# A change to a kernel

A Trainium2 kernel in raw Bass. Each change is traced through the code before it is run; then its result is given, and at the end why.

## The inputs

From the reference program:

~~~python
D_MODEL = 2048
BATCH = 1
SEQ = 512
DEPTH = 1
DEC_BATCH = 1
DEC_SEQ = 64
PAST_LEN = 256
CHUNK = 64
RMS_EPS = 1e-6
ROPE_BASE = 10000.0
MIX_WIDTH = D_MODEL
RET_WIDTH = MIX_WIDTH // 2
RET_HEADS = 8
RET_DV = RET_WIDTH // RET_HEADS
RET_DK = RET_DV
MLSTM_WIDTH = MIX_WIDTH - RET_WIDTH
MLSTM_HEADS = 4
MLSTM_DV = MLSTM_WIDTH // MLSTM_HEADS
MLSTM_DK = MLSTM_DV // 2
IN_SIZES = (RET_HEADS * RET_DK, RET_HEADS * RET_DK, RET_WIDTH, RET_WIDTH,
            MLSTM_HEADS * MLSTM_DK, MLSTM_HEADS * MLSTM_DK, MLSTM_WIDTH, MLSTM_WIDTH,
            MLSTM_HEADS, MLSTM_HEADS)
IN_COLS = sum(IN_SIZES)
PEER_HEADS = 8
PEER_QDIM = 256
N_KEYS = 128
N_EXPERTS = N_KEYS * N_KEYS
PEER_TOPK = 16
EXPERT_BLOCK = 128
PLE_DIM = 256
kernel_name = 'hymba_retention_mlstm_peer_stream_step'
_drawn_inputs = setup_inputs
def setup_inputs(seed: int = 0) -> dict:
    key = jax.random.key(seed)
    ks = jax.random.split(key, 32)
    def nrm(k, shape, scale):
        return scale * jax.random.normal(k, shape, jnp.float32)
    b_gates = jnp.concatenate([
        nrm(ks[10], (DEPTH, MLSTM_HEADS), 0.1),
        jnp.linspace(3.0, 6.0, MLSTM_HEADS, dtype=jnp.float32)[None, :] + nrm(ks[11], (DEPTH, MLSTM_HEADS), 0.1)],
        axis=-1)
    return {
        'x_prompt': nrm(ks[0], (BATCH, SEQ, D_MODEL), 1.0),
        'x_sample': nrm(ks[1], (DEC_BATCH, DEC_SEQ, D_MODEL), 1.0),
        'p_prompt': nrm(ks[2], (DEPTH, BATCH, SEQ, PLE_DIM), 1.0),
        'p_sample': nrm(ks[3], (DEPTH, DEC_BATCH, DEC_SEQ, PLE_DIM), 1.0),
        'state_ret': nrm(ks[4], (DEPTH, DEC_BATCH, RET_HEADS, RET_DK, RET_DV), 1.0),
        'state_mlstm_C': nrm(ks[5], (DEPTH, DEC_BATCH, MLSTM_HEADS, MLSTM_DK, MLSTM_DV), 0.5),
        'state_mlstm_n': nrm(ks[6], (DEPTH, DEC_BATCH, MLSTM_HEADS, MLSTM_DK), 0.5),
        'state_mlstm_m': nrm(ks[7], (DEPTH, DEC_BATCH, MLSTM_HEADS), 1.0),
        'g_mix': 1.0 + nrm(ks[8], (DEPTH, D_MODEL), 0.05),
        'w_in': nrm(ks[9], (DEPTH, D_MODEL, IN_COLS), D_MODEL ** -0.5),
        'b_gates': b_gates,
        'g_ret': 1.0 + nrm(ks[12], (DEPTH, RET_WIDTH), 0.05),
        'g_mlstm': 1.0 + nrm(ks[13], (DEPTH, MLSTM_WIDTH), 0.05),
        'w_out': nrm(ks[14], (DEPTH, MIX_WIDTH, D_MODEL), MIX_WIDTH ** -0.5),
        'g_ffn': 1.0 + nrm(ks[15], (DEPTH, D_MODEL), 0.05),
        'w_peer_q': nrm(ks[16], (DEPTH, D_MODEL, PEER_HEADS * PEER_QDIM), D_MODEL ** -0.5),
        'peer_keys1': nrm(ks[17], (DEPTH, N_KEYS, PEER_QDIM // 2), (PEER_QDIM // 2) ** -0.5),
        'peer_keys2': nrm(ks[18], (DEPTH, N_KEYS, PEER_QDIM // 2), (PEER_QDIM // 2) ** -0.5),
        'peer_u': nrm(ks[19], (DEPTH, N_EXPERTS, D_MODEL), D_MODEL ** -0.5),
        'peer_v': nrm(ks[20], (DEPTH, N_EXPERTS, D_MODEL), 0.5),
        'g_ple': 1.0 + nrm(ks[21], (DEPTH, D_MODEL), 0.05),
        'w_ple_gate': nrm(ks[22], (DEPTH, D_MODEL, D_MODEL), D_MODEL ** -0.5),
        'w_ple_proj': nrm(ks[23], (DEPTH, PLE_DIM, D_MODEL), PLE_DIM ** -0.5),
        'g_final': 1.0 + nrm(ks[24], (D_MODEL,), 0.05),
    }
def setup_inputs(seed=0):
    import zlib
    import numpy as np
    out = dict(_drawn_inputs(seed))
    spreads = {}
    factors = {'g_ple': 6.676}
    for name, (base, spread) in spreads.items():
        noise = np.random.default_rng([zlib.crc32(name.encode()), seed]).standard_normal(out[name].shape)
        drawn = base * np.exp(spread * noise) if base else spread * noise
        out[name] = __import__('jax').numpy.asarray(drawn.astype(out[name].dtype))
    for name, factor in factors.items():
        out[name] = (out[name] * factor).astype(out[name].dtype)
    return out
~~~

## The kernel

This version passes the check below. Parts that the changes do not touch are left out, as marked.

~~~python
# ... lines 1 to 3 stand in the diff
from concourse import mybir
F32 = mybir.dt.float32
U32 = mybir.dt.uint32
ALU = mybir.AluOpType
ACT = mybir.ActivationFunctionType
AX_X = mybir.AxisListType.X
P = 128
D = 2048
KT = D // P
PROMPT, SAMPLE = 512, 64
NB = PROMPT // P + 1
SB = NB - 1
PAST = 256
EPS = 1e-6
RH, RD = 8, 128
MH, MK, MV = 4, 128, 256
# ... lines 20 to 27 left out
GROUPS = [[0], [1, 2], [3, SB]]
MAXB = 2
WQ = 4
KQ = KT // WQ
CG = 512
ZG = ZC // CG
DG = D // CG
G_RV, G_MK, G_MV, G_RG, G_MO = 6, 8, 10, 10, 12
IN_COL = [CG * i for i in range(6)] + [4 * RW + CG * i for i in range(4)] + [3 * RW, 3 * RW + CG] + [6 * RW, 6 * RW + CG]
EH, NKEY, TOPK = 8, 128, 16
HH = 2 * EH
NPICK = EH * TOPK
PAIRS = 4
PP = NPICK // PAIRS
PLE = 256
PK = PLE // P
GRP = 8
DEEP = 4
LAG = 12
ROWS = [NPICK // 2 if t == SB else NPICK for t in range(NB)]
ROW0 = [sum(ROWS[:t]) for t in range(NB)]
# ... lines 49 to 57 stand in the diff
    return in_at(g, ZG) + 1 + CHAIN_AT[g][1] * x
def q_at(g, x):
    return out_at(g, DG) + CHAIN_AT[g][1] * x
# ... lines 61 to 67 stand in the diff
NC = sum(n * w for _, n, w in PAIR_ROWS)
LOWEST = -3.0e38
FAR = 1.0e30
# ... lines 71 to 77 stand in the diff
def constants():
    inv = np.float32(10000.0) ** (-np.arange(HALF, dtype=np.float32) / np.float32(HALF))
    pos = np.concatenate([np.arange(PROMPT), PAST + np.arange(SAMPLE), PAST + np.arange(SAMPLE)]).astype(np.float32)
    ang = (pos[:, None] * inv[None, :]).astype(np.float32)
    rope = np.stack([np.cos(ang), np.sin(ang)], 1).astype(np.float32)
    rope = rope.reshape(NB, P, RD).transpose(1, 0, 2).reshape(P, NB * RD)
    i = np.arange(P)
# ... lines 85 to 91 stand in the diff
        down = np.where(i[:, None] < n, np.exp(-(i[:, None] + 1.0) * LOG_GAMMA[None, :]), 0.0) * RD ** -0.5
        gam += [up, down]
    misc = np.concatenate([far, np.eye(P), keep, fold, iota] + gam + [np.ones((P, 1)), rope], 1)
    return {"c_misc": misc.astype(np.float32)}
class Order:
    def __init__(self, nc, eng, name):
        self.eng, self.sem, self.n = eng, nc.alloc_semaphore(name), 0
    def did(self, ins):
        self.n += 1
        ins.then_inc(self.sem, 1)
    def wait(self):
        self.eng.wait_ge(self.sem, self.n)
class Beside:
    def __init__(self, program):
        self.program, self.at = program, -1e9
# ... lines 107 to 112 left out
    def finish(self):
        self.upto(1e9)
def braid(*programs):
    live = [[-1e9, i, p] for i, p in enumerate(programs)]
    while live:
        first = min(live, key=lambda x: (x[0], x[1]))
        yield first[0]
        try:
            first[0] = max(first[0], next(first[2]))
# ... lines 122 to 142 stand in the diff
    def __init__(self):
        self.use0, self.mm0, self.mm_after = {}, {}, []
        mm = 0
        order = []
        for g, grp in enumerate(GROUPS):
# ... lines 148 to 151 left out
        for what, g, groups, per in order:
# ... lines 153 to 156 left out
    def end(self, what, g):
        groups = ZG if what == "in" else DG
        return self.mm_after[self.use0[what, g] + groups - 1]
# ... lines 160 to 163 left out
        for what, g in [("mix", 0), ("ffn", 0), ("mix", 1), ("ffn", 1), ("ple", 0), ("mix", 2), ("ffn", 2),
                        ("ple", 1), ("ple", 2)]:
# ... lines 166 to 174 left out
    return sum(len(x) for x in GROUPS[:g])
def embed_base(e):
    return sum(len(x) for x in EMBEDS[:e])
# ... lines 178 to 182 left out
def build(nc, a, out):
    with ExitStack() as ctx:
        def sb(name, shape, dt=F32):
            return ctx.enter_context(nc.sbuf_tensor(name, shape, dt))
        def sem(name):
            return nc.alloc_semaphore(name)
        ring = sb("ring", [P, 8, D])
        arena = sb("arena", [P, 2 * D + 10240 + 2 * D])
        cx = sb("cx", [P, D])
        W = sb("W", [P, KT, CG])
        actT = sb("actT", [P, KT, MAXB * P])
        misc = sb("misc", [P, NMISC])
        keysT = sb("keysT", [P, 2 * NKEY])
        eidx = sb("eidx", [P, 4, NPICK], U32)
        gate = sb("gate", [P, 4, NPICK])
# ... lines 198 to 210 left out
        gel = sb("gel", [P, DEEP, GRP])
        wts = sb("wts", [P, DEEP, GRP])
        hss, hms, hrt, hrd = (sb(x, [P, RH + MH]) for x in ("hss", "hms", "hrt", "hrd"))
        dens = sb("dens", [P, 4, MH])
# ... lines 215 to 224 stand in the diff
        def hslot(t):
            at = (0, B0, B0 + D, 0, D)[t]
            return arena[:, at:at + D]
        def z(g, j, c0, c1):
# ... lines 229 to 233 left out
        def eslot(t):
            return (0, 1, 2, 3, 0)[t]
# ... lines 236 to 267 left out
        def q_parts(g):
# ... lines 269 to 272 left out
            sc = arena[:, big:big + HH * n * P].rearrange("p (x t) -> p x t", x=HH)
            big += HH * n * P
            return qT, sc, big, small
        def pick_parts(g):
            _, _, big, small = q_parts(g)
# ... lines 278 to 283 left out
        wp = X[:, 0:2 * D].rearrange("p (k d) -> p k d", k=PK)
        ybuf = X[:, 3 * D:4 * D]
        third = X[:, 2 * D:3 * D].rearrange("p (k t) -> p k t", k=KT)
        pin = ybuf[:, 0:3 * PLE].rearrange("p (b c) -> p b c", b=3)
# ... lines 288 to 293 stand in the diff
        mprev = stat[0:MH, 100:100 + NB]
        kept = stat[0:MH, 106:108]
        fin_at = {}
        for e, ts in enumerate(EMBEDS):
# ... lines 298 to 311 left out
        mm = sem("products")
        z_taken, rg_taken, added, q_taken, scored, s_taken, sc_free = (
# ... lines 314 to 317 left out
        g_mm, g_b, g_tr, g_row, r_dve, r_act, r_mm, r_cols = (
            sem("g_" + x) for x in ("mm", "biased", "turned", "rows", "rdve", "ract", "rmm", "cols"))
        roped, tq, te, ps_r, s_r, po_r, pu_r, su, o_c, sq_r, ms_r, rt_r, rd_r, or_n = (
            sem("r_" + x) for x in ("roped", "turned", "te", "scores", "masked", "out", "upd", "s_new", "out_c", "sq",
                                    "mean", "root", "inv", "normed"))
        tm, te_m, mxb, qh, th, te_h, wk, dwx, dwe, ps_m, s_m, po_m, pu_a, pu_b, cu_a, cu, sq_m, ms_m, rt_m, rd_m, om_c = (
            sem("l_" + x) for x in ("turned", "te", "max_bcast", "qhat", "turned_h", "te_h", "wkey", "dw_x", "dw", "scores",
                                    "masked", "out", "upd_a", "upd_b", "c_new_a", "c_new", "sq", "mean", "root", "inv", "out_c"))
        sgd, ob_r, ob_m, pt_r, pt_m, mc_r, mc_m = (
# ... lines 327 to 334 stand in the diff
            sem("e_" + x) for x in ("p_in", "wp_in", "p_turned", "p_copied", "sigmoid", "proj", "scaled", "added"))
        gf_in, f_sq, f_ms, f_rt, f_rs, y_ready, y_out = (
            sem("y_" + x) for x in ("gain_in", "squared", "mean", "rooted", "inverted", "ready", "out"))
        dve_o, act_o = Order(nc, nc.vector, "dve_order"), Order(nc, nc.scalar, "act_order")
        def load_w(sp, w, what, g, after_first=None):
            wv = w.rearrange("(k p) c -> p k c", p=P)
            for i in range(ZG if what == "in" else DG):
                U = prod.use0[what, g] + i
                c0 = IN_COL[i] if what == "in" else i * CG
# ... lines 344 to 383 left out
        def sp_embed(sp, e):
            ts, n, base = EMBEDS[e], len(EMBEDS[e]), embed_base(e)
            if e == 0:
# ... lines 387 to 394 stand in the diff
                if t < SB:
                    sp.dma_start(pin[:, j, :], a["p_prompt"][0, 0, t * P:(t + 1) * P, :]).then_inc(p_in, 16)
                else:
                    for c in range(2):
                        sp.dma_start(pin[c * SAMPLE:(c + 1) * SAMPLE, j, :], a["p_sample"][0, 0]).then_inc(p_in, 16)
# ... lines 400 to 403 left out
            load_w(sp, a["w_ple_gate"][0], "ple", e)
# ... lines 405 to 410 stand in the diff
            sp_chain(sp, 0)
# ... lines 412 to 417 stand in the diff
            sp.wait_ge(c_out, 16 * 2 + 32)
            sp.wait_ge(n_out, 32)
            sp.wait_ge(m_out, 32)
            sp.wait_ge(y_out, 16 * NB)
# ... lines 422 to 447 stand in the diff
                ins = pe.transpose(bank(dst_bank)[:, x * P:(x + 1) * P], src[:, k * P:(k + 1) * P], ident)
            ins.then_inc(n_tr, 1)
        def act_turned(act, what, g, q, j, n, gain, src_bank):
            act.wait_ge(n_tr, counts.quarter0[what, g] + q * n + j + 1)
# ... lines 452 to 462 left out
        def pe_product(pe, what, g, n, lhs, room, at, side=None, after=None):
# ... lines 464 to 677 left out
        def pe_scores(pe, g):
# ... lines 679 to 692 left out
            for i in range(DG):
                U = prod.use0["q", g] + i
                for q in range(WQ):
# ... lines 696 to 700 left out
                    for c in range(4):
# ... lines 702 to 707 left out
                        if q == WQ - 1:
                            ins.then_inc(mm, 1)
                    if q < WQ - 1:
                        ins.then_inc(used[q], 1)
                    if i == 0 and q == 1:
                        pe_h_turn(pe, g, DG - 1)
# ... lines 714 to 719 stand in the diff
                pe.wait_ge(q_taken, (2 + e) * HH)
                pe.wait_ge(s_taken, (2 + e) * HH)
            if e:
                pe.wait_ge(e_sig, DG * base)
                pe.wait_ge(e_mul, DG * base)
            pe.wait_ge(p_in, 16 * (base + n + (1 if ts[-1] == SB else 0)))
            for k in range(PK):
                for j in range(n):
# ... lines 728 to 734 stand in the diff
                ins.then_inc(f_mm, 1)
# ... lines 736 to 765 left out
        def tensor(pe):
# ... lines 767 to 775 left out
            for g in range(len(GROUPS)):
                if g == 1:
                    pe.wait_ge(q_taken, HH)
                    pe.wait_ge(s_taken, HH)
                if g == 2:
                    pe_embed(pe, 0)
                    pe.wait_ge(e_sig, DG)
                    pe.wait_ge(e_mul, DG)
# ... lines 784 to 789 stand in the diff
            yield at(x)
            act.activation(junk, src, ACT.Square, accum_out=ncol(i, 0)).then_inc(n_sq, 1)
# ... lines 792 to 794 left out
        def act_in(act, g):
            grp, n, b0 = GROUPS[g], len(GROUPS[g]), blocks_before(g)
# ... lines 797 to 961 left out
        def act_sample_states(act):
            for f in range(2):
                yield in_at(2, 7.5 + f)
                act.wait_ge(s_out, 32 + 16 * (f + 1))
                act.dma_start(v_S(2)[:, 4 * f:4 * f + 4, :], a["state_ret"][0, 0, 4 * f:4 * f + 4].rearrange("h k v -> k h v")).then_inc(sS_in, 16)
            yield in_at(2, G_RG + 0.25 + 2.2)
            act.wait_ge(c_out, 16 * 3)
            act.dma_start(v_C(2), a["state_mlstm_C"][0, 0].rearrange("h k v -> k h v")).then_inc(sC_in, 16)
# ... lines 970 to 994 left out
        def act_scores(act, g):
            grp, n, b0 = GROUPS[g], len(GROUPS[g]), blocks_before(g)
            fresh = n * P - (SAMPLE if SB in grp else 0)
            qT, sc, _, _ = q_parts(g)
            parts = pick_parts(g)
            junk = X[:, 8192:10240]
# ... lines 1001 to 1010 stand in the diff
            def scores():
                for q in range(DG):
                    yield out_at(g, q + 1.6) if q < DG - 1 else q_at(g, 0.55)
                    turned(q)
                    if q == DG - 1:
                        act.wait_ge(added, DG * (b0 + n))
                        for j, t in enumerate(grp):
                            if j:
                                act.wait_ge(n_sq, counts.stat["ffn", g, j])
                            yield from act_rs(act, counts.stat["ffn", g, j], hslot(t), junk, lambda x: q_at(g, x), 0.6 + 0.1 * j)
                for i in range(DG):
                    done = HH * g + 4 * i
                    yield q_at(g, i + 1)
                    for c in range(4):
                        act.wait_ge(mm, prod.mm0["q", g] + 4 * i + (c | 1) + 1)
                        if i:
                            act.wait_ge(scored, done - 4 + c + 1)
                        src = bank(2 * (i % 2) + c // 2)[:, c % 2 * MAXB * P:c % 2 * MAXB * P + fresh]
                        if SB in grp:
                            act.copy(qT[:, c, fresh:n * P], src[:, fresh - SAMPLE:fresh])
                        act.copy(qT[:, c, 0:fresh], src).then_inc(q_taken, 1)
                    yield q_at(g, i + 1.4)
                    if i == 0:
                        act.wait_ge(n_rs, counts.stat["ffn", g, n - 1] + 1)
                    for c in range(4):
                        x = done + c
                        act.wait_ge(scored, done + (c | 1) + 1)
                        for j in range(n):
                            at = c % 2 * MAXB * P + j * P
# ... lines 1040 to 1049 stand in the diff
                return embed_at(e, x)
            yield at(0)
            if e < 2:
                for t in GROUPS[e + 1]:
                    act.wait_ge(picked[t], PAIRS)
            act.wait_ge(n_sq, counts.stat["ple", e, 0])
# ... lines 1056 to 1062 stand in the diff
                    act_turned(act, "ple", e, q, j, n, 2, q if ts[-1] == SB else (q * n + j) % 6)
            for j, t in enumerate(ts):
# ... lines 1065 to 1102 left out
        def act_finals(act):
            yield in_at(2, 4)
            act.wait_ge(r_dve, 3 * 3)
            with nc.allow_non_contiguous_dma(reason="four numbers"):
                act.dma_start(out["m_prompt"][0].rearrange("o h -> h o"), kept[:, 0:1]).then_inc(m_out, 16)
                act.dma_start(out["m_sample"][0].rearrange("o h -> h o"), kept[:, 1:2]).then_inc(m_out, 16)
# ... lines 1109 to 1122 left out
        def scalar(act):
# ... lines 1124 to 1137 left out
            act.copy(gT[:, :, :].rearrange("p i k -> p (i k)"), bank(7)[:, 0:4 * KT]).then_inc(g_c, 1)
            act.wait_ge(g_c, 1)
            act.wait_ge(k_t, 1)
# ... lines 1141 to 1147 stand in the diff
                return in_at(g, x)
            for j, t in enumerate(grp):
                i = counts.stat["mix", g, j]
                yield from dve_rs(dve, i, at, 0.07)
                dve.wait_ge(n_rs, i + 1)
                gam = M_GAM + (2 * RH if t == SB else 0)
                dve.tensor_scalar(rsg[:, j, :], misc[:, gam:gam + 2 * RH], rs_of("mix", g, j), None, ALU.mult).then_inc(rsg_r, 1)
# ... lines 1155 to 1161 left out
        def dve_rows(dve, g):
            grp, n, b0 = GROUPS[g], len(GROUPS[g]), blocks_before(g)
# ... lines 1164 to 1397 left out
        def sixteen(dve, vals, idx, src, spare):
            o = dve_o
            o.did(dve.max(vals[:, 0:8], src))
            o.wait()
            o.did(dve.max_index(idx[:, 0:8], vals[:, 0:8], src))
            o.did(dve.match_replace(spare, vals[:, 0:8], src, LOWEST))
            o.wait()
            o.did(dve.max(vals[:, 8:16], spare))
            o.wait()
            return dve.max_index(idx[:, 8:16], vals[:, 8:16], spare)
        def dve_picks(dve, g):
            grp, n, b0 = GROUPS[g], len(GROUPS[g]), blocks_before(g)
            o = dve_o
            _, sc, _, _ = q_parts(g)
            parts = pick_parts(g)
            def split(name, **dims):
                return parts[name].rearrange("p (a b) -> p a b", **dims)
            sc2, cand2, hot = parts["sc2"], parts["cand2"], split("hot", a=TOPK)
            top, topi, ti = split("top", a=4), split("topi", a=4).bitcast(U32), split("ti", a=4)
# ... lines 1417 to 1491 stand in the diff
                return embed_at(e, x)
            if ts[-1] == SB:
# ... lines 1494 to 1496 left out
                dve.tensor_copy(hslot(SB), psum[:, 4:8, :].rearrange("p b c -> p (b c)")).then_inc(folded, 1)
            for j in range(n):
                yield from dve_rs(dve, counts.stat["ple", e, j], at, 2.22 + 0.5 * j)
            for i in range(DG):
                for j, t in enumerate(ts):
# ... lines 1502 to 1508 left out
                    hc = hslot(t)[:, i * CG:(i + 1) * CG]
# ... lines 1510 to 1524 left out
        def dve_gather(dve):
            last = 0
            for what, x in gather_order():
                if what == "c":
# ... lines 1529 to 1533 left out
                    dve.scalar_tensor_tensor(out=cx[:, :], in0=hslot(x), scalar=ncol(i, 3), in1=cx[:, :],
                                             op0=ALU.mult, op1=ALU.mult).then_inc(c_ready, 1)
                    dve.wait_ge(c_ready, x + 1)
                    if x == SB:
# ... lines 1538 to 1549 stand in the diff
                    dve.tensor_tensor_reduce(row, row, cx[:, :], 1.0, 0.0, ALU.mult, ALU.add,
                                             dots[:, n % DEEP, c:c + 1]).then_inc(u_used, 1)
                else:
                    yield last + 0.5
                    if c == 0:
                        dve.wait_ge(gelud, n + 1)
# ... lines 1556 to 1570 stand in the diff
            block.scalar(scalar)
# ... lines 1572 to 1593 left out
~~~

## The check

Each version is built for the chip and then run in the instruction-level simulator with its race detector on. The run must end, and the outputs must be finite and agree with the reference within bounds. A version can fail by a data race, a semaphore race, a deadlock, NaN or inf, wrong values, a read of memory that it has not written, or a refusal by the build. The simulator fills memory that was never written with NaN and refuses most reads of bytes that still belong to an earlier tile. The race detector takes semaphore waits and drains, with what follows from them, as order. Queue order serves between TensorE's matmuls and transposes, except in the row-tile case below; on another engine it does not order a compute instruction's write after an earlier compute instruction's read, whatever the distance. It also counts as data races, when nothing orders them, two engines on one PSUM bank and 32-partition quadrant, reads included; two matmuls from different row tiles of one tiling mode into one bank and quadrant; and two Pool instructions in which different Q7 cores both read or both write the same 16 partitions, the cores being counted from each operand's start partition. A wait on an engine's compute instruction covers its earlier compute instructions. Most reads of SBUF or PSUM bytes last written under another tensor's name are refused, padding included.

## Change 1, to the kernel above

~~~diff
--- before.py
+++ after.py
@@ -1,3 +1,4 @@
+from collections import Counter, deque
 from contextlib import ExitStack
 import numpy as np
 import concourse.bass as bass
@@ -49,9 +50,19 @@
 NROWS = sum(ROWS)
 EMBEDS = [[0], [1, 2, 3], [SB]]
 HALF = RD // 2
-CHAIN_AT = {0: (-89, 4.0), 1: (12, 4.7), 2: (190, 6.3)}
-EMBED_AT = {0: (170, 1.2), 1: (525, 1.3), 2: (700, 1.0)}
-PICK_STEP = {1: 7.2, 2: 21.5}
+DENSE = [1, 2]
+TOKENS = len(DENSE) * P
+BATCH = 4
+NBATCH = TOKENS // BATCH
+VT = 4
+NVG = NKEY // VT
+CHUNK = 8
+WIDE = (144, 384)
+CHAIN_AT = {0: (-89, 4.0), 1: (12, 4.7), 2: (172, 8.2)}
+EMBED_AT = {0: (143, 1.7), 1: (556, 0.55), 2: (700, 1.0)}
+PICK_STEP = {1: 4.0, 2: 9.0}
+BUILD_AT = (398, 0.36)
+DENSE_AT = (425, 4.05)
 def in_at(g, x):
     return CHAIN_AT[g][0] + 5 + CHAIN_AT[g][1] * x
 def out_at(g, x):
@@ -61,7 +72,16 @@
 def pick_at(g, i, j, x):
     if g == 0:
         return q_at(0, 1.5 + x) if i == 0 else 11 * (i - 1) + 11 * x
-    return q_at(g, 1.5) + PICK_STEP[g] * (2 * i + j + x)
+    return q_at(g, 1.5) + PICK_STEP[g] * (pick_turns(g).index((i, j)) + x)
+def pick_turns(g):
+    n = len(GROUPS[g])
+    if g == 2:
+        return [(i, j) for j in range(n) for i in range(PAIRS)]
+    return [(i, j) for i in range(PAIRS) for j in range(n)]
+def build_at(x):
+    return BUILD_AT[0] + BUILD_AT[1] * x
+def dense_at(x):
+    return DENSE_AT[0] + DENSE_AT[1] * x
 def embed_at(e, x):
     return EMBED_AT[e][0] + EMBED_AT[e][1] * x
 PAIR_ROWS = [(0, 1, 16), (1, 1, 8), (2, 1, 5), (3, 1, 4), (4, 1, 3), (5, 3, 2), (8, 8, 1)]
@@ -71,7 +91,7 @@
 LOG_GAMMA = np.log(1.0 - 2.0 ** (-5.0 - np.arange(RH)))
 M_FAR, M_ID, M_KEEP, M_FOLD = 0, P, 2 * P, 3 * P
 M_IOTA = 4 * P
-M_GAM = M_IOTA + NC
+M_GAM = M_IOTA + P
 M_ONE = M_GAM + 2 * 2 * RH
 M_ROPE = M_ONE + 1
 NMISC = M_ROPE + NB * RD
@@ -85,7 +105,7 @@
     far = np.where(i[:, None] <= i[None, :], 0.0, FAR)
     keep = (i[:, None] <= i[None, :]).astype(float)
     fold = (i[:, None] % SAMPLE == i[None, :] % SAMPLE).astype(float)
-    iota = np.broadcast_to(np.arange(NC), (P, NC))
+    iota = np.broadcast_to(np.arange(P), (P, P))
     gam = []
     for n in (P, SAMPLE):
         up = np.exp((i[:, None] + 1.0) * LOG_GAMMA[None, :])
@@ -122,21 +142,35 @@
         except StopIteration:
             live = [x for x in live if x is not first]
 def gather_order():
-    v = 0
+    later = deque()
     for t in range(NB):
-        if t:
-            for _ in range(3):
-                yield "v", v
-                v += 1
+        for _ in range(3):
+            if later and later[0][0] == "v":
+                yield later.popleft()
         yield "c", t
         for u in range(ROW0[t], ROW0[t] + ROWS[t]):
             yield "u", u
-            if u + 1 - v > LAG:
-                yield "v", v
-                v += 1
-    while v < NROWS:
-        yield "v", v
-        v += 1
+            if t not in DENSE:
+                later.append(("v", u))
+            elif u % GRP == GRP - 1:
+                later.append(("w", u // GRP))
+            if later:
+                what, x = later[0]
+                if u >= (x if what == "v" else x * GRP) + LAG:
+                    yield later.popleft()
+    yield from later
+def ring_plan():
+    plan, last, arrivals = {}, {}, Counter()
+    for what, x in gather_order():
+        if what in "uv":
+            wide = what == "u" and WIDE[0] <= x < WIDE[1]
+            slot = x % 8 if wide else x % 4 + (4 if what == "v" else 0)
+            arrivals[slot] += 1
+            plan[what, x] = (slot, arrivals[slot], last.get(slot))
+            last[slot] = (what, x)
+    return plan
+def v_rows(x):
+    return sum(max(0, min(x, ROW0[t] + ROWS[t]) - ROW0[t]) for t in range(NB) if t not in DENSE)
 def block_of(row):
     return max(t for t in range(NB) if ROW0[t] <= row)
 class Products:
@@ -215,10 +249,12 @@
         psum = ctx.enter_context(nc.psum_tensor("psum", [P, 8, 512], F32))
         s_keep = nc.dram_tensor("s_scratch", (P, RW), F32, kind="Internal").ap()
         c_keep = nc.dram_tensor("c_scratch", (P, MW), F32, kind="Internal").ap()
+        a_keep = nc.dram_tensor("a_scratch", (TOKENS, NKEY * NKEY), F32, kind="Internal").ap()
+        plan = ring_plan()
         def bank(n, width=512):
             return psum[:, n, 0:width]
         far, ident, keep, fold = (misc[:, x:x + P] for x in (M_FAR, M_ID, M_KEEP, M_FOLD))
-        iota, one = misc[:, M_IOTA:M_IOTA + NC], misc[:, M_ONE:M_ONE + 1]
+        iota, iota_p, one = misc[:, M_IOTA:M_IOTA + NC], misc[:, M_IOTA:M_IOTA + P], misc[:, M_ONE:M_ONE + 1]
         X0 = 2 * D
         X = arena[:, X0:X0 + 10240]
         B0 = X0 + 10240
@@ -288,6 +324,24 @@
         pT = X[:, 8192:8192 + 3 * PLE].rearrange("p (k t) -> p k t", k=PK)
         def gfin(e):
             return X[:, 0:D] if len(EMBEDS[e]) == 3 else X[:, 2 * D:3 * D]
+        Wf = W[:, :, :].rearrange("p k c -> p (k c)")
+        first_u, second_u = (Wf[:, x:x + TOKENS].bitcast(U32) for x in (0, TOKENS))
+        first_f, second_f = Wf[:, 2 * TOKENS:3 * TOKENS], Wf[:, 3 * TOKENS:4 * TOKENS]
+        indexT, weightT = Wf[:, 4 * TOKENS:6 * TOKENS], Wf[:, 6 * TOKENS:7 * TOKENS]
+        def hot1(b):
+            return Wf[:, 2048 + b % 2 * 512:2560 + b % 2 * 512].rearrange("p (t i) -> p t i", t=BATCH)
+        def hot2(b):
+            return Wf[:, 3072 + b % 2 * 512:3584 + b % 2 * 512].rearrange("p (t i) -> p t i", t=BATCH)
+        def a_stage(b):
+            return Wf[:, 4096 + b % 4 * 512:4608 + b % 4 * 512]
+        def v_tiles(m):
+            return (X[:, 0:VT * D] if m % 2 == 0 else Wf).rearrange("p (x d) -> p x d", x=VT)
+        def a_chunk(c):
+            at = actT[:, :, :].rearrange("p k t -> p (k t)")
+            return at[:, c % 2 * 2048:(c % 2 + 1) * 2048].rearrange("p (b e) -> p b e", b=len(DENSE))
+        def a_turned(m):
+            at = 8192 + m % 2 * 1024
+            return X[:, at:at + 1024].rearrange("p (b x t) -> p b x t", b=len(DENSE), x=VT)
         sig = X[:, 9216:10240].rearrange("p (i c) -> p i c", i=2)
         grows, krows = ring[0:KT, 0, 0:4 * P], ring[:, 1, 0:2 * P]
         prod, counts = Products(), Counts()
@@ -327,8 +381,12 @@
             sem("b_" + x) for x in ("sig_r", "obuf_r", "obuf_m", "turned_r", "turned_m", "copied_r", "copied_m"))
         exq, exd = sem("exp_ready"), sem("exp_done")
         picked = [sem(f"picked{t}") for t in range(NB)]
-        u_in = [sem(f"u_in{i}") for i in range(4)]
-        v_in = [sem(f"v_in{i}") for i in range(4)]
+        ring_in = [sem(f"ring_in{i}") for i in range(8)]
+        split, index_t, index_c, hots, a_mm, a_c, at_tr, at_c, d_done, d_add = (
+            sem("d_" + x) for x in ("split", "index_turned", "index_copied", "hots", "a_mm", "a_copied", "a_turned",
+                                    "a_turned_copied", "product", "added"))
+        a_out = [sem(f"d_a_out{i}") for i in range(4)]
+        chunk_in, tiles_in = [sem("d_chunk0"), sem("d_chunk1")], [sem("d_tiles0"), sem("d_tiles1")]
         u_used, v_used, gelud, weighted, g_in, c_ready, zeroed, folded, f_mm = (
             sem("x_" + x) for x in ("u_used", "v_used", "gelu", "weighted", "gain_in", "c_ready", "zeroed", "folded", "fold_mm"))
         p_in, wp_in, p_t, p_c, e_sig, e_proj, e_mul, e_add = (
@@ -387,8 +445,7 @@
                 sp.wait_ge(picked[1], PAIRS)
                 sp.wait_ge(picked[2], PAIRS)
             elif e == 1:
-                sp.wait_ge(picked[3], PAIRS)
-                sp.wait_ge(picked[SB], PAIRS)
+                sp.wait_ge(d_done, 4 * NVG)
             else:
                 sp.wait_ge(y_out, 16 * base)
             for j, t in enumerate(ts):
@@ -405,6 +462,28 @@
             if n == 3:
                 sp.wait_ge(e_proj, DG * (base + n))
                 load_final(sp, e)
+        def sp_dense(sp):
+            for b in range(NBATCH):
+                sp.wait_ge(a_c, b + 1)
+                sp.dma_start(a_keep[b * BATCH:(b + 1) * BATCH, :].rearrange("t (i k) -> i t k", i=NKEY),
+                             a_stage(b).rearrange("p (t k) -> p t k", t=BATCH)).then_inc(a_out[b % 4], 16)
+            sp.wait_ge(picked[3], PAIRS)
+            sp.wait_ge(picked[SB], PAIRS)
+            for i in range(4):
+                sp.wait_ge(a_out[i], 16 * NBATCH // 4)
+            for m in range(NVG):
+                if m * VT % CHUNK == 0:
+                    c = m * VT // CHUNK
+                    if c >= 2:
+                        sp.wait_ge(at_tr, (c - 1) * CHUNK // VT)
+                    for b in range(len(DENSE)):
+                        sp.dma_start(a_chunk(c)[:, b, :], a_keep[b * P:(b + 1) * P, c * CHUNK * NKEY:(c + 1) * CHUNK * NKEY]
+                                     ).then_inc(chunk_in[c % 2], 16)
+                if m >= 2:
+                    sp.wait_ge(d_done, 4 * (m - 1))
+                for x in range(VT):
+                    e0 = (m * VT + x) * NKEY
+                    sp.dma_start(v_tiles(m)[:, x, :], a["peer_v"][0, e0:e0 + NKEY, :]).then_inc(tiles_in[m % 2], 16)
         def load_final(sp, e):
             sp.dma_start(gfin(e), a["g_final"].rearrange("(o d) -> o d", o=1).to_broadcast([P, D])).then_inc(gf_in, 16)
         def sync(sp):
@@ -412,6 +491,7 @@
             sp_chain(sp, 1)
             sp_embed(sp, 0)
             sp_chain(sp, 2)
+            sp_dense(sp)
             sp_embed(sp, 1)
             sp_embed(sp, 2)
             sp.wait_ge(s_out, 16 * 2 + 32 + 32)
@@ -422,26 +502,25 @@
         off = bass.IndirectOffsetOnAxis
         def gpsimd(pool):
             for what, x in gather_order():
-                if what == "c":
+                if what in "cw":
                     continue
                 t = block_of(x)
                 r = x - ROW0[t]
                 ix = eidx[:, eslot(t), r:r + 1]
+                slot, _, last = plan[what, x]
                 if what == "u":
                     if t < SB and r % PP == 0:
                         pool.wait_ge(picked[t], r // PP + 1)
                     elif r == 0:
                         pool.wait_ge(picked[t], PAIRS)
-                    if x >= 4:
-                        pool.wait_ge(u_used, x - 3)
-                    else:
+                    if x < 4:
                         pool.wait_ge(k_c, 1)
                         pool.wait_ge(g_c, 1)
-                    pool.indirect_dma_start(ring[:, x % 4, :], None, a["peer_u"][0], off(ix, 0)).then_inc(u_in[x % 4], 16)
-                else:
-                    if x >= 4:
-                        pool.wait_ge(v_used, x - 3)
-                    pool.indirect_dma_start(ring[:, 4 + x % 4, :], None, a["peer_v"][0], off(ix, 0)).then_inc(v_in[x % 4], 16)
+                if last and last[0] == "u":
+                    pool.wait_ge(u_used, last[1] + 1)
+                elif last:
+                    pool.wait_ge(v_used, v_rows(last[1]) + 1)
+                pool.indirect_dma_start(ring[:, slot, :], None, a["peer_u" if what == "u" else "peer_v"][0], off(ix, 0)).then_inc(ring_in[slot], 16)
         def pe_turn(pe, what, g, q, j, n, src, dst_bank):
             for x in range(4):
                 k = 4 * q + x
@@ -714,6 +793,54 @@
                     if i and q == 0:
                         score(i - 1)
             score(DG - 1)
+        def pe_build(pe):
+            pe.wait_ge(q_taken, 3 * HH)
+            pe.wait_ge(s_taken, 3 * HH)
+            pe.wait_ge(split, 1)
+            for f, src in enumerate((first_f, second_f)):
+                for b in range(len(DENSE)):
+                    at = f * TOKENS + b * P
+                    pe.transpose(bank(6)[:, at:at + P], src[:, b * P:(b + 1) * P], ident)
+            for b, t in enumerate(DENSE):
+                ins = pe.transpose(bank(7)[:, b * P:(b + 1) * P], gate[:, eslot(t), :], ident)
+            ins.then_inc(index_t, 1)
+            for b in range(NBATCH):
+                pe.wait_ge(hots, b + 1)
+                if b >= 4:
+                    pe.wait_ge(a_c, b - 3)
+                for x in range(BATCH):
+                    ins = pe.matmul(bank(b % 4)[:, x * P:(x + 1) * P], hot1(b)[:, x, :], hot2(b)[:, x, :], start=True, stop=True)
+                ins.then_inc(a_mm, 1)
+        def pe_dense(pe):
+            def turn(m):
+                c = m * VT // CHUNK
+                pe.wait_ge(chunk_in[c % 2], 16 * len(DENSE) * (c // 2 + 1))
+                if m:
+                    pe.wait_ge(at_c, m)
+                else:
+                    pe.wait_ge(index_c, 1)
+                for b in range(len(DENSE)):
+                    for x in range(VT):
+                        k = m * VT % CHUNK + x
+                        ins = pe.transpose(bank(6 + b)[:, x * P:(x + 1) * P], a_chunk(c)[:, b, k * NKEY:(k + 1) * NKEY], ident)
+                ins.then_inc(at_tr, 1)
+            pe.wait_ge(a_c, NBATCH)
+            turn(0)
+            for m in range(NVG):
+                if m + 1 < NVG:
+                    turn(m + 1)
+                pe.wait_ge(at_c, m + 1)
+                pe.wait_ge(tiles_in[m % 2], 16 * VT * (m // 2 + 1))
+                for i in range(4):
+                    at = 4 * m + i
+                    if at >= 3:
+                        pe.wait_ge(d_add, at - 2)
+                    for half in range(2):
+                        c0 = (i % 2 * 2 + half) * 512
+                        for x in range(VT):
+                            ins = pe.matmul(bank(at % 3 * 2 + half), a_turned(m)[:, i // 2, x, :], v_tiles(m)[:, x, c0:c0 + 512],
+                                            start=(x == 0), stop=(x == VT - 1))
+                    ins.then_inc(d_done, 1)
         def pe_embed(pe, e):
             ts, n, base = EMBEDS[e], len(EMBEDS[e]), embed_base(e)
             if e < 2:
@@ -728,7 +855,9 @@
                     ins = pe.transpose(bank(6 + k)[:, j * P:(j + 1) * P], pin[:, j, k * P:(k + 1) * P], ident)
             ins.then_inc(p_t, 1)
             pe.wait_ge(p_c, e + 1)
-            pe.wait_ge(v_used, ROW0[ts[-1]] + ROWS[ts[-1]])
+            if 1 in ts:
+                pe.wait_ge(d_add, 4 * NVG)
+            pe.wait_ge(v_used, v_rows(ROW0[ts[-1]] + ROWS[ts[-1]]))
             if ts[-1] == SB:
                 for q in range(4):
                     ins = pe.matmul(bank(4 + q), fold, hslot(SB)[:, q * 512:(q + 1) * 512], start=True, stop=True)
@@ -784,6 +913,8 @@
                 pe_in(pe, g)
                 pe_out(pe, g)
                 pe_scores(pe, g)
+            pe_build(pe)
+            pe_dense(pe)
             for e in range(1, len(EMBEDS)):
                 pe_embed(pe, e)
         def act_rs(act, i, src, junk, at, x):
@@ -1001,10 +1132,10 @@
             def turned(q):
                 for j in range(n):
                     act_turned(act, "ffn", g, q, j, n, 1, (2, 6)[q % 2] + j)
-            def exps(i):
-                for j in range(n):
+            def exps():
+                for at, (i, j) in enumerate(pick_turns(g)):
                     yield pick_at(g, i, j, 0.62)
-                    x = PAIRS * b0 + i * n + j
+                    x = PAIRS * b0 + at
                     s = parts[f"sm{x % 2}"]
                     act.wait_ge(exq, x + 1)
                     act.activation(s, s, ACT.Exp).then_inc(exd, 1)
@@ -1040,10 +1171,25 @@
                             ins = act.activation(sc[:, 4 * i + c, j * P:(j + 1) * P], bank(4 + 2 * (i % 2) + c // 2)[:, at:at + P], ACT.Identity,
                                                  scale=rs_of("ffn", g, j))
                         ins.then_inc(s_taken, 1)
-            def all_exps():
-                for i in range(PAIRS):
-                    yield from exps(i)
-            yield from braid(scores(), all_exps())
+            yield from braid(scores(), exps())
+        def act_build(act):
+            yield build_at(-1)
+            act.wait_ge(index_t, 1)
+            act.copy(indexT, bank(6))
+            act.copy(weightT, bank(7)[:, 0:TOKENS]).then_inc(index_c, 1)
+            for b in range(NBATCH):
+                yield build_at(b + 1.2)
+                act.wait_ge(a_mm, b + 1)
+                if b >= 4:
+                    act.wait_ge(a_out[b % 4], 16 * (b // 4))
+                act.copy(a_stage(b), bank(b % 4)).then_inc(a_c, 1)
+        def act_dense(act):
+            for m in range(NVG):
+                yield dense_at(m - 1 + 0.3)
+                act.wait_ge(at_tr, m + 1)
+                if m >= 2:
+                    act.wait_ge(d_done, 4 * (m - 1))
+                act.copy(a_turned(m).rearrange("p b x t -> p b (x t)"), psum[:, 6:8, :]).then_inc(at_c, 1)
         def act_embed(act, e):
             ts, n, base = EMBEDS[e], len(EMBEDS[e]), embed_base(e)
             def at(x):
@@ -1056,7 +1202,9 @@
             act.wait_ge(p_t, e + 1)
             act.copy(pT[:, :, 0:n * P], psum[:, 6:8, 0:n * P]).then_inc(p_c, 1)
             if ts[-1] != SB:
-                act.wait_ge(v_used, ROW0[ts[-1]] + ROWS[ts[-1]])
+                if 1 in ts:
+                    act.wait_ge(d_add, 4 * NVG)
+                act.wait_ge(v_used, v_rows(ROW0[ts[-1]] + ROWS[ts[-1]]))
             for q in range(4):
                 for j in range(n):
                     yield at(1 + 0.3 * q)
@@ -1141,7 +1289,7 @@
             act.copy(keysT[:, :], bank(6)[:, 0:2 * P]).then_inc(k_c, 1)
             act.wait_ge(misc_in, 16)
             Beside(braid(act_rows_gelu(act), act_chain(act, 0), act_chain(act, 1), act_embed(act, 0), act_chain(act, 2),
-                         act_sample_states(act), act_finals(act), act_embed(act, 1), act_embed(act, 2))).finish()
+                         act_sample_states(act), act_finals(act), act_build(act), act_dense(act), act_embed(act, 1), act_embed(act, 2))).finish()
         def dve_in(dve, g):
             grp, n, b0 = GROUPS[g], len(GROUPS[g]), blocks_before(g)
             def at(x):
@@ -1417,75 +1565,114 @@
             cand, cidx = split("cand", a=2), split("cidx", a=2)
             best, besti, ef = split("best", a=2), split("besti", a=2).bitcast(U32), parts["ef"]
             bestf, sums = parts["bestf"], parts["sums"]
-            for i in range(PAIRS):
-                for j, t in enumerate(grp):
-                    x = PAIRS * b0 + i * n + j
-                    sm = split(f"sm{x % 2}", a=2)
-                    for c in range(4):
-                        yield pick_at(g, i, j, 0.08 * c)
-                        o.wait()
-                        dve.wait_ge(s_taken, HH * g + 4 * i + c + 1)
-                        o.did(sixteen(dve, top[:, c, :], topi[:, c, :], sc[:, 4 * i + c, j * P:(j + 1) * P], sc2))
-                    yield pick_at(g, i, j, 0.32)
-                    tb = top.rearrange("p (h t) k -> p h t k", t=2)
+            for at, (i, j) in enumerate(pick_turns(g)):
+                t, x = grp[j], PAIRS * b0 + at
+                sm = split(f"sm{x % 2}", a=2)
+                for c in range(4):
+                    yield pick_at(g, i, j, 0.08 * c)
                     o.wait()
-                    o.did(dve.tensor_copy(ti, topi))
+                    dve.wait_ge(s_taken, HH * g + 4 * i + c + 1)
+                    o.did(sixteen(dve, top[:, c, :], topi[:, c, :], sc[:, 4 * i + c, j * P:(j + 1) * P], sc2))
+                yield pick_at(g, i, j, 0.32)
+                tb = top.rearrange("p (h t) k -> p h t k", t=2)
+                o.wait()
+                o.did(dve.tensor_copy(ti, topi))
+                o.wait()
+                ib = ti.rearrange("p (h t) k -> p h t k", t=2)
+                o.did(dve.tensor_scalar(ib[:, :, 0, :], ib[:, :, 0, :], float(NKEY), None, ALU.mult))
+                o.wait()
+                for src, dst in ((tb, cand), (ib, cidx)):
+                    c0 = 0
+                    for r0, rows_, w in PAIR_ROWS:
+                        if rows_ == 1:
+                            oo = dst[:, :, c0:c0 + w]
+                            y1 = src[:, :, 0, r0:r0 + 1].to_broadcast([P, 2, w])
+                            y2 = src[:, :, 1, 0:w]
+                        else:
+                            oo = dst[:, :, c0:c0 + rows_ * w].rearrange("p h (n w) -> p h n w", n=rows_)
+                            y1 = src[:, :, 0, r0:r0 + rows_].rearrange("p h (n o) -> p h n o", o=1).to_broadcast([P, 2, rows_, w])
+                            y2 = src[:, :, 1, 0:w].rearrange("p h (o w) -> p h o w", o=1).to_broadcast([P, 2, rows_, w])
+                        o.did(dve.tensor_tensor(oo, y1, y2, ALU.add))
+                        c0 += rows_ * w
+                    yield pick_at(g, i, j, 0.4)
+                for e in range(2):
                     o.wait()
-                    ib = ti.rearrange("p (h t) k -> p h t k", t=2)
-                    o.did(dve.tensor_scalar(ib[:, :, 0, :], ib[:, :, 0, :], float(NKEY), None, ALU.mult))
+                    o.did(sixteen(dve, best[:, e, :], besti[:, e, :], cand[:, e, :], cand2))
+                    yield pick_at(g, i, j, 0.48 + 0.06 * e)
+                o.wait()
+                if x >= 2:
+                    dve.wait_ge(exd, x - 1)
+                dve.tensor_tensor(sm, best, best[:, :, 0:1].to_broadcast([P, 2, TOPK]), ALU.subtract).then_inc(exq, 1)
+                o.did(dve.tensor_copy(bestf, parts["besti"].bitcast(U32)))
+                for e in range(2):
+                    yield pick_at(g, i, j, 0.65 + 0.12 * e)
                     o.wait()
-                    for src, dst in ((tb, cand), (ib, cidx)):
-                        c0 = 0
-                        for r0, rows_, w in PAIR_ROWS:
-                            if rows_ == 1:
-                                oo = dst[:, :, c0:c0 + w]
-                                y1 = src[:, :, 0, r0:r0 + 1].to_broadcast([P, 2, w])
-                                y2 = src[:, :, 1, 0:w]
-                            else:
-                                oo = dst[:, :, c0:c0 + rows_ * w].rearrange("p h (n w) -> p h n w", n=rows_)
-                                y1 = src[:, :, 0, r0:r0 + rows_].rearrange("p h (n o) -> p h n o", o=1).to_broadcast([P, 2, rows_, w])
-                                y2 = src[:, :, 1, 0:w].rearrange("p h (o w) -> p h o w", o=1).to_broadcast([P, 2, rows_, w])
-                            o.did(dve.tensor_tensor(oo, y1, y2, ALU.add))
-                            c0 += rows_ * w
-                        yield pick_at(g, i, j, 0.4)
-                    for e in range(2):
-                        o.wait()
-                        o.did(sixteen(dve, best[:, e, :], besti[:, e, :], cand[:, e, :], cand2))
-                        yield pick_at(g, i, j, 0.48 + 0.06 * e)
+                    bf = bestf[:, e * TOPK:(e + 1) * TOPK].rearrange("p (k o) -> p k o", o=1)
+                    io = iota.rearrange("p (o c) -> p o c", o=1)
+                    o.did(dve.tensor_tensor(hot, bf.to_broadcast([P, TOPK, NC]), io.to_broadcast([P, TOPK, NC]), ALU.is_equal))
                     o.wait()
-                    if x >= 2:
-                        dve.wait_ge(exd, x - 1)
-                    dve.tensor_tensor(sm, best, best[:, :, 0:1].to_broadcast([P, 2, TOPK]), ALU.subtract).then_inc(exq, 1)
-                    o.did(dve.tensor_copy(bestf, parts["besti"].bitcast(U32)))
-                    for e in range(2):
-                        yield pick_at(g, i, j, 0.65 + 0.12 * e)
-                        o.wait()
-                        bf = bestf[:, e * TOPK:(e + 1) * TOPK].rearrange("p (k o) -> p k o", o=1)
-                        io = iota.rearrange("p (o c) -> p o c", o=1)
-                        o.did(dve.tensor_tensor(hot, bf.to_broadcast([P, TOPK, NC]), io.to_broadcast([P, TOPK, NC]), ALU.is_equal))
-                        o.wait()
-                        o.did(dve.tensor_tensor(hot, hot, cidx[:, e:e + 1, :].to_broadcast([P, TOPK, NC]), ALU.mult))
-                        o.wait()
-                        o.did(dve.tensor_reduce(ef[:, e * TOPK:(e + 1) * TOPK], hot, AX_X, ALU.add))
-                    yield pick_at(g, i, j, 0.9)
+                    o.did(dve.tensor_tensor(hot, hot, cidx[:, e:e + 1, :].to_broadcast([P, TOPK, NC]), ALU.mult))
                     o.wait()
-                    es = eslot(t)
-                    mine = slice(i * PP, (i + 1) * PP)
-                    o.did(dve.tensor_copy(eidx[:, es, mine], ef))
-                    dve.wait_ge(exd, x + 1)
-                    o.did(dve.tensor_reduce(sums[:, 0:2], sm, AX_X, ALU.add))
+                    o.did(dve.tensor_reduce(ef[:, e * TOPK:(e + 1) * TOPK], hot, AX_X, ALU.add))
+                yield pick_at(g, i, j, 0.9)
+                o.wait()
+                es = eslot(t)
+                mine = slice(i * PP, (i + 1) * PP)
+                o.did(dve.tensor_copy(eidx[:, es, mine], ef))
+                dve.wait_ge(exd, x + 1)
+                o.did(dve.tensor_reduce(sums[:, 0:2], sm, AX_X, ALU.add))
+                o.wait()
+                o.did(dve.reciprocal(sums[:, 2:4], sums[:, 0:2]))
+                o.wait()
+                ins = dve.tensor_tensor(gate[:, es, mine].rearrange("p (h k) -> p h k", k=TOPK), sm,
+                                        sums[:, 2:4].rearrange("p (h o) -> p h o", o=1).to_broadcast([P, 2, TOPK]), ALU.mult)
+                if t == SB and i == PAIRS - 1:
+                    o.did(ins)
                     o.wait()
-                    o.did(dve.reciprocal(sums[:, 2:4], sums[:, 0:2]))
+                    o.did(dve.tensor_copy(eidx[SAMPLE:P, es, 0:NPICK // 2], eidx[SAMPLE:P, es, NPICK // 2:]))
                     o.wait()
-                    ins = dve.tensor_tensor(gate[:, es, mine].rearrange("p (h k) -> p h k", k=TOPK), sm,
-                                            sums[:, 2:4].rearrange("p (h o) -> p h o", o=1).to_broadcast([P, 2, TOPK]), ALU.mult)
-                    if t == SB and i == PAIRS - 1:
-                        o.did(ins)
-                        o.wait()
-                        o.did(dve.tensor_copy(eidx[SAMPLE:P, es, 0:NPICK // 2], eidx[SAMPLE:P, es, NPICK // 2:]))
-                        o.wait()
-                        ins = dve.tensor_copy(gate[SAMPLE:P, es, 0:NPICK // 2], gate[SAMPLE:P, es, NPICK // 2:])
-                    ins.then_inc(picked[t], 1)
+                    ins = dve.tensor_copy(gate[SAMPLE:P, es, 0:NPICK // 2], gate[SAMPLE:P, es, NPICK // 2:])
+                ins.then_inc(picked[t], 1)
+        def dve_build(dve):
+            o = dve_o
+            yield build_at(-2)
+            dve.wait_ge(mm, prod.end("q", 2))
+            dve.wait_ge(weighted, (ROW0[DENSE[-1]] + ROWS[DENSE[-1]]) // GRP)
+            o.wait()
+            for b, t in enumerate(DENSE):
+                o.did(dve.tensor_scalar(first_u[:, b * P:(b + 1) * P], eidx[:, eslot(t), :], 7, None, ALU.logical_shift_right))
+                o.did(dve.tensor_scalar(second_u[:, b * P:(b + 1) * P], eidx[:, eslot(t), :], NKEY - 1, None, ALU.bitwise_and))
+            o.wait()
+            o.did(dve.tensor_copy(first_f, first_u))
+            dve.tensor_copy(second_f, second_u).then_inc(split, 1)
+            for b in range(NBATCH):
+                yield build_at(b)
+                if b == 0:
+                    dve.wait_ge(index_c, 1)
+                if b >= 2:
+                    dve.wait_ge(a_mm, b - 1)
+                ts = slice(b * BATCH, (b + 1) * BATCH)
+                o.did(dve.tensor_tensor(hot1(b), iota_p.rearrange("p (o i) -> p o i", o=1).to_broadcast([P, BATCH, P]),
+                                        indexT[:, ts].rearrange("p (t o) -> p t o", o=1).to_broadcast([P, BATCH, P]), ALU.is_equal))
+                for x in range(BATCH):
+                    t = b * BATCH + x
+                    ins = dve.tensor_scalar(hot2(b)[:, x, :], iota_p, indexT[:, TOKENS + t:TOKENS + t + 1], weightT[:, t:t + 1],
+                                            ALU.is_equal, ALU.mult)
+                ins.then_inc(hots, 1)
+        def dve_dense(dve):
+            dve_waited = False
+            for m in range(NVG):
+                for i in range(4):
+                    yield dense_at(m + 0.25 * (i + 1))
+                    at = 4 * m + i
+                    if not dve_waited:
+                        dve.wait_ge(added, DG * NB)
+                        dve_waited = True
+                    dve.wait_ge(d_done, at + 1)
+                    if m:
+                        dve.wait_ge(d_add, at - 3)
+                    hc = hslot(DENSE[i // 2])[:, i % 2 * 1024:(i % 2 + 1) * 1024].rearrange("p (b c) -> p b c", b=2)
+                    dve.tensor_tensor(hc, psum[:, at % 3 * 2:at % 3 * 2 + 2, :], hc, ALU.add).then_inc(d_add, 1)
         def dve_embed(dve, e):
             ts, n, base = EMBEDS[e], len(EMBEDS[e]), embed_base(e)
             def at(x):
@@ -1538,12 +1725,20 @@
                         dve.memset(hslot(x)[SAMPLE:P, :], 0.0).then_inc(zeroed, 1)
                         dve.wait_ge(zeroed, 1)
                     continue
+                if what == "w":
+                    t = block_of(x * GRP)
+                    yield last + 0.5
+                    dve.wait_ge(gelud, x + 1)
+                    mine = gate[:, eslot(t), x * GRP - ROW0[t]:(x + 1) * GRP - ROW0[t]]
+                    dve.tensor_tensor(mine, gel[:, x % DEEP, :], mine, ALU.mult).then_inc(weighted, 1)
+                    continue
                 t = block_of(x)
-                n, c, slot = x // GRP, x % GRP, x % 4
+                n, c = x // GRP, x % GRP
+                slot, arrival, _ = plan[what, x]
                 if what == "u":
                     last = x
                     yield x
-                    dve.wait_ge(u_in[slot], 16 * (x // 4 + 1))
+                    dve.wait_ge(ring_in[slot], 16 * arrival)
                     if c == 0 and n >= DEEP:
                         dve.wait_ge(gelud, n - DEEP + 1)
                     row = ring[:, slot, :]
@@ -1556,15 +1751,15 @@
                         dve.tensor_tensor(wts[:, n % DEEP, :], gel[:, n % DEEP, :], gate[:, eslot(t), x - ROW0[t]:x - ROW0[t] + GRP],
                                           ALU.mult).then_inc(weighted, 1)
                         dve.wait_ge(weighted, n + 1)
-                    dve.wait_ge(v_in[slot], 16 * (x // 4 + 1))
-                    if x:
-                        dve.wait_ge(v_used, x)
-                    dve.scalar_tensor_tensor(out=hslot(t), in0=ring[:, 4 + slot, :], scalar=wts[:, n % DEEP, c:c + 1],
+                    dve.wait_ge(ring_in[slot], 16 * arrival)
+                    if v_rows(x):
+                        dve.wait_ge(v_used, v_rows(x))
+                    dve.scalar_tensor_tensor(out=hslot(t), in0=ring[:, slot, :], scalar=wts[:, n % DEEP, c:c + 1],
                                              in1=hslot(t), op0=ALU.mult, op1=ALU.add).then_inc(v_used, 1)
         def vector(dve):
             dve.wait_ge(misc_in, 16)
             Beside(braid(dve_gather(dve), dve_chain(dve, 0), dve_chain(dve, 1), dve_embed(dve, 0), dve_chain(dve, 2),
-                         dve_embed(dve, 1), dve_embed(dve, 2))).finish()
+                         dve_build(dve), dve_dense(dve), dve_embed(dve, 1), dve_embed(dve, 2))).finish()
         with nc.Block() as block:
             block.sync(sync)
             block.tensor(tensor)
~~~

### Trace

1. The diff, in order:
- Constants: new TOKENS=256, BATCH=4, NBATCH=64, NVG=32, CHUNK=8, WIDE, and new braid times; `pick_turns`.
- `misc`: iota widens from NC=50 to 128 columns.
- `gather_order`, `ring_plan`, `v_rows`: the eight ring slots; blocks 1 and 2 yield "w" in place of "v".
- Buffers: DRAM `a_keep`; views of W, X and actT.
- Semaphores: `ring_in`, ten `d_` ones, `a_out`, `chunk_in`, `tiles_in`.
- SP: `sp_dense`; the `sp_embed(1)` wait. Pool: waits from the plan.
- PE: `pe_build` (banks 0-3, 6, 7), `pe_dense` (0-5, 6, 7).
- ACT: `act_build`, `act_dense`, exps in turn order. DVE: picks flattened, `dve_build`, `dve_dense`, "w" rows.

2. Space. NMISC grows by 78 fp32, 312 bytes per partition. Several allocations are left out, so the total cannot be formed. `M_GAM = M_IOTA + P` matches the (P, P) iota, and `iota` still slices NC columns. Closed.

3. Gather order. Block 0 appends v rows; v0 pops at u=12, v115 at u=127. At t=1 three more go (116 to 118), then v119 at u=131 and v127 at u=139. w16 (rows 128-135) pops at u=140, w47 at u=388. v384 then pops at u=396. Every v of block 0 precedes the embed at 143.

4. Does a wide slot overwrite a live v row? u148 takes slot 4, last held by v124. Pool waits `v_used, v_rows(124)+1` = 125, that row's own increment. At the narrow end, v384 takes slot 4, last held by u380: `u_used` 381. u384 takes slot 0 after u376. `arrivals` rises once per slot use and DVE waits `16 * arrival`. Each refill waits for the consumer, which waited for the full earlier count, so increments of two DMAs do not mix. The first four u rows keep the `k_c` and `g_c` waits that protect ring slots 0 and 1. Closed.

5. v accumulation. `v_rows(384)`=128, so v384 waits for all of block 0. Final counts: 128, then 256 after block 3, 320 after SB; the embeds use the same function. The "w" update waits `gelud, x+1`, reads `gel` and multiplies gate in place. `weighted` remains one per group, 48 after w47, so the `n + 1` wait at group 48 is right. ACT's reuse wait on `gel` is left out; the last dense reader increments `weighted` as before.

6. Pick order. Group 2 runs block 3's four pairs, then SB's. `x = PAIRS*b0 + at` is the same in exps and picks, so `exq`, `exd` and the `sm` parity agree. Could ACT block in an exp before producing scores that DVE needs? q_at(2,0)=325.6. Scores i=3 are at 361.7; exp index 2 is at 361.5 and needs pair 2, whose scores are at 353.5. Exp index 3 is at 370.5. Group 1: pair 3's scores are at 123.3, its exp at 136.1. The last group-1 pick ends at 141.65, before the embed's wait at 143. Block 3's picks end near 374, before u384. No cycle.

7. Build inputs. `dve_build` at 397.3 waits for the last q product, freeing W from PE, and `weighted` 48, ready at 388.5. Shift by 7 and mask 127 invert first*128+second. `first_u` and `second_u` occupy W 0-511, the floats 512-1023, `indexT` 1024-1535, `weightT` 1536-1791, hots 2048-4095, stage 4096-6143: disjoint. DVE waits between the integer write and the copy. The `split` increment is on the last copy and covers the earlier one. The local `def split` in `dve_picks` shadows the semaphore only there.

8. Build loop. b=0: `hots` 1, bank 0, `a_c` 1. b=4: PE waits `a_c` 1 for bank 0; ACT waits `a_out[0]` 16 before stage 0. b=2: DVE waits `a_mm` 1 before rewriting hot slot 0. b=63: DVE waits 62, PE waits 60, ACT waits `a_out[3]` 240. Are four `start=True` matmuls in one bank harmful? The Trainium skill's PSUM page says first_mm clears bits and not data; nothing accumulates afterwards, so each quarter keeps its product. Duplicate experts are summed by the contraction over 128 picks. The two pointer scalars in `hot2` are both fp32, so they share a dtype, as the Trainium skill's scalar-operand page requires.

9. DRAM. The stage holds (i; t,k), and the store writes rows t at i*128+k. SP waits 256 on each `a_out` before reading `a_keep`. Loads of `v_tiles(1)` over all of W also follow: `a_out` implies `a_c`, `a_mm` and `hots`, so all hot, index and weight reads have ended. X columns 0-8191 are loaded after `picked[3]` and `picked[SB]`, with PE's scores ended by `a_c`. Closed.

10. Dense buffers. Chunk c=2 comes at m=4 and waits `at_tr` 2, the last turns of chunk 0. Tiles m=2 wait `d_done` 4, all products of m=0. `a_turned(2)` waits the same. Turn(m+1) precedes products m on PE: turn(4) needs chunk 2, issued after SP at m=3 passed `d_done` 8 (through m=1), already available. At m=31, SP waits 120, products through m=29. `tiles_in[1]` then expects 1024: 16 loads times four DMAs times 16. No cycle.

11. Dense PSUM. Product at uses banks 2*(at%3) and the next. at=3 waits `d_add` 1, which freed banks 0 and 1; at=127 waits 125. Banks 0-3 are clear by `a_c` 64, banks 4 and 5 by `s_taken` 48, banks 6 and 7 by `index_c`. Later turns wait `at_c`. Each half is its own group in its own bank. The DVE adds read two banks against two 512-column pieces; a repeat to the same h piece waits `at-3`, the increment four products earlier. `c_ready` and `added` order earlier reads and writes of h.

12. Braid of the dense part. The last ACT build copy is at 421.1, dense copy 0 at 422.2. Copy m needs `d_done` 4(m-1), whose latest PE wait is on DVE's add at m-2+0.25, earlier than m-0.7. The last add is at 554.6, before embed 1 at 556. v511 pops at u=523. SP reaches `sp_dense` after chain 2's loads, which await only earlier work. Does a_stage backpressure need DVE? It needs only SP and its DMA. Closed.

13. Handover to embed 1. SP waits `d_done` 128 before refilling X or W. `pT` is written after `p_t`, behind the dense products on PE; `sig` overlaps `a_turned` but ACT waits `d_add` 128. PE waits `d_add` too before turning h. DVE's later h reads follow ACT's statistics. The unseen embed lines are unchanged. Closed.

14. Forecast: no printed path fails. The riskiest new access is the tile load over all of W while index and hot data live there; `sp.wait_ge(a_out[i], 16 * NBATCH // 4)` closes it. What remains is space in the left-out allocations and the left-out chain and embed yields under the new times. A pass is expected.

Verdict before the run: it passes the check (chance of passing: 80 in 100).

### Result

The version passed the check. It also gave the right result on a Trainium2 chip.

## Why change 1 passed

A near version failed with a semaphore race:

~~~text
SemaphoreRace: PE (I-5388) waits for semaphore $223 d_tiles0 >= 16, which can be met by SP (I-774) (incremented it to 16) and also by SP (I-777) (incremented it to 64): on hardware the wait may pass after either.
~~~

From that version to this one:

~~~diff
--- before.py
+++ after.py
@@ -831,4 +831,5 @@
                     turn(m + 1)
                 pe.wait_ge(at_c, m + 1)
+                pe.wait_ge(tiles_in[m % 2], 16 * VT * (m // 2 + 1))
                 for i in range(4):
                     at = 4 * m + i
@@ -838,6 +839,4 @@
                         c0 = (i % 2 * 2 + half) * 512
                         for x in range(VT):
-                            if i == 0 and half == 0:
-                                pe.wait_ge(tiles_in[m % 2], 16 * (VT * (m // 2) + x + 1))
                             ins = pe.matmul(bank(at % 3 * 2 + half), a_turned(m)[:, i // 2, x, :], v_tiles(m)[:, x, c0:c0 + 512],
                                             start=(x == 0), stop=(x == VT - 1))
~~~

The easiest place to break is the `peer_v` tile load. For each m, `sp_dense` starts `VT` = 4 DMAs into the four parts of `v_tiles(m)`, all incrementing `tiles_in[m % 2]` by 16, with no wait among them.

The Trainium skill's DMA page says that a semaphore counts engine completions, and that two DMAs in flight on one semaphore can meet a partial count before the earlier one has landed. Only the full sum identifies the data. `pe.wait_ge(tiles_in[m % 2], 16 * VT * (m // 2 + 1))` asks for that sum: 64 at m=0, 1024 at m=31.

Loads m and m+2 share a semaphore, but SP first waits `d_done` 4(m+1). That covers products m, which follow PE's full wait, so the sum holds nothing from a later load.

The near version waited per tile for `16 * (VT * (m // 2) + x + 1)`. Its first wait, `d_tiles0 >= 16`, is the one in the message: I-774 raised the count to 16 and I-777 to 64, so either may meet it. PE could then multiply an expert tile still partly unwritten. The rule comes from both the message and the skill page. The near version on a chip: not run; harm is likely.

The trace in hindsight. The forecast was right. Step 10 came closest: it bounds the `tiles_in` refills by `d_done` and recounts 1024 at m=31. It never asked whether a partial count could identify one of four DMAs in flight; step 4 reasoned about mixed increments only for `ring_in`. Step 2 left space open, step 5 the left-out ACT wait on `gel`, and step 13 the unseen embed lines; step 14 repeats the space and braid doubts. The simulator pass settles these for the build and the check, and the chip run gave the right result.

To carry over. When a change lets several DMAs in flight share one semaphore, check that the consumer waits for the sum of all of them, and that the next DMA on that semaphore is issued only after that wait has been passed or after all the DMAs that it counts have completed.
